# A change to a kernel

A Trainium2 kernel in Tile. Each change is traced through the code before it is run; then its result is given, and at the end why.

## The inputs

From the reference program:

~~~python
D_MODEL = 1024
BATCH = 1
SEQ = 256
DEPTH = 2
GRID_W = 64
CTX_LEN = 256
EPS = 1e-6
MLA_HEADS = 8
Q_LORA = 256
KV_LORA = 128
QK_NOPE = 64
QK_ROPE = 32
V_HEAD = 64
QK_HEAD = QK_NOPE + QK_ROPE
ROPE_BASE = 10000.0
Q_BLOCK = 128
FNET_GROUPS = 4
FNET_GROUP_DIM = 64
FNET_C = FNET_GROUPS * FNET_GROUP_DIM
CONV_C = 256
CONV_W = 31
N_BRANCH = 3
PEER_HEADS = 8
N_KEYS = 128
N_EXPERTS = N_KEYS * N_KEYS
D_KEY = 128
PEER_TOPK = 16
PEER_CHUNK = 128
KV_IN = KV_LORA + QK_ROPE
REST_SPLITS = [Q_LORA, Q_LORA + FNET_C, Q_LORA + FNET_C + 2 * CONV_C]
IN_COLS = KV_IN + Q_LORA + FNET_C + 2 * CONV_C + N_BRANCH * D_MODEL
HEAD_DIM = 64
N_HEADS = D_MODEL // HEAD_DIM
SWA_Q_HEADS = N_HEADS // 2
SWA_KV_HEADS = max(1, SWA_Q_HEADS // 4)
MOBA_HEADS = N_HEADS - SWA_Q_HEADS
SWA_WIDTH = SWA_Q_HEADS * HEAD_DIM
SWA_KV_WIDTH = SWA_KV_HEADS * HEAD_DIM
MOBA_WIDTH = MOBA_HEADS * HEAD_DIM
MIX_WIDTH = SWA_WIDTH + MOBA_WIDTH
SWA_WINDOW = 128
SWA_BLOCK = 128
MOBA_BLOCK = 256
def setup_inputs(seed=0):
    out = dict(first_inputs(seed))
    for name, value in second_inputs(seed + 1).items():
        if name != "x":
            out[name + "_2"] = value
    return out
def setup_inputs(seed=0):
    import zlib
    import numpy as np
    out = dict(_drawn_inputs(seed))
    spreads = {}
    factors = {'ctx': 3.669,
     'g_norm1': 6.839,
     'g_ckv': 8.0,
     'g_cq': 8.0,
     'g_qn': 8.0,
     'g_kn': 8.0,
     'b_dw': 6.181,
     'g_cln': 8.0,
     'b_cln': 8.0,
     'g_norm2': 4.405,
     'ada_b_2': 8.919,
     'mix_b_in_2': 20.298,
     'attn_sinks_2': 18.407,
     'group_gain_2': 22.096,
     'norm_pre_2': 6.517,
     'norm_post_2': 7.055}
    for name, (base, spread) in spreads.items():
        noise = np.random.default_rng([zlib.crc32(name.encode()), seed]).standard_normal(out[name].shape)
        drawn = base * np.exp(spread * noise) if base else spread * noise
        out[name] = __import__('jax').numpy.asarray(drawn.astype(out[name].dtype))
    for name, factor in factors.items():
        out[name] = (out[name] * factor).astype(out[name].dtype)
    return out
~~~

## The kernel

This version passes the check below. Parts that the changes do not touch are left out, as marked.

~~~python
import math
from contextlib import ExitStack, contextmanager
import numpy as np
import concourse.bass as bass
import concourse.bacc as bacc
import concourse.tile as tile
from concourse import mybir
from concourse.bass_utils import run_bass_kernel_spmd
F32 = mybir.dt.float32
F32R = mybir.dt.float32r
U32 = mybir.dt.uint32
I32 = mybir.dt.int32
AF = mybir.ActivationFunctionType
OP = mybir.AluOpType
AX = mybir.AxisListType
PSUM = bass.MemoryType.PSUM
DRAM = bass.MemoryType.DRAM
P = 128
D = 1024
T = 256
L = 2
EPS = 1e-6
NH = 8
QKH = 96
DFF = 2816
NF = DFF // P
NEG = -1e30
LOW = -3.0e38
STAIR = [16 // (i + 1) for i in range(16)]
NCAND = sum(STAIR)
SHIFT = 383
def _layout(parts):
    off, o = {}, 0
    for name, n in parts:
        off[name] = (o, o + n)
        o += n
    return off, o
VOFF, NV = _layout(
# ... lines 39 to 47 left out
COFF, NC = _layout(
# ... lines 49 to 53 left out
NCR = COFF["cs"][0]
def _constants():
    c = np.zeros((P, NC), np.float32)
    def put(name, a):
        a = np.asarray(a, np.float32)
        c[: a.shape[0], COFF[name][0] : COFF[name][0] + a.shape[1]] = a
# ... lines 60 to 65 left out
    col = np.tile(np.arange(64, dtype=np.float32), rows)
# ... lines 67 to 69 left out
    sgn = np.tile(np.concatenate([-np.ones(8), np.ones(8)]), 2)
# ... lines 71 to 80 left out
    at = 2 * np.pi * (np.outer(kt, kt) % T) / T
# ... lines 82 to 93 left out
def _blocks(w, cols=None):
    k, m = w.shape
    return w.reshape(k // P, P, m // P, P).transpose(2, 1, 0, 3)
def _pieces(w):
    k, m = w.shape
    return np.ascontiguousarray(
        w.reshape(k // P, P, m // P, P).transpose(2, 0, 1, 3).reshape(-1, 8, P, P).transpose(0, 2, 1, 3)
    )
def _col(v):
    return np.asarray(v).reshape(-1, P).T
def prepare(i):
# ... lines 105 to 110 left out
    def put(name, v):
        vecs[:, VOFF[name][0] : VOFF[name][1]] = v
# ... lines 113 to 139 left out
    def mod(w):
        n = w.shape[1] // 512
        w = w.reshape(2, 4, P, n, 2, T).transpose(3, 4, 0, 2, 1, 5)
        return np.ascontiguousarray(w).reshape(n * 4, P, 8, P)
# ... lines 144 to 179 left out
    return {k: np.ascontiguousarray(v) for k, v in a.items()}
def interleave(main, filler, ratio, drain=False):
    owed = 0.0
    for cost in main:
        owed += cost * ratio
        while owed > 0:
            c = next(filler, None)
            if c is None:
                owed = -1e18
                break
            owed -= c
    if drain:
        for _ in filler:
            pass
class Kernel:
    def __init__(self, tc, A, out, ctx, stop=None):
        self.tc, self.nc, self.A, self.out, self.ctx, self.stop = tc, tc.nc, A, out, ctx, stop
        self.n = 0
        self.filler = iter(())
    def fill(self, n):
        for _ in range(n):
            next(self.filler, None)
    def uid(self, s):
        self.n += 1
        return f"{s}_{self.n}"
    def pool(self, name, bufs=1, **k):
        return self.tc.tile_pool(name=name, bufs=bufs, reuse_waits="tile", **k)
    def t(self, pool, shape, tag, dt=F32, bufs=None):
        return pool.tile(shape, dt, name=self.uid(tag), tag=tag, bufs=bufs)
    def ps(self, tag):
        if tag == "ad":
            return self.t(self.psum0, [P, 512], tag, bufs=1)
        return self.t(self.psum, [P, 512], tag, bufs=self.psb[tag])
    @contextmanager
    def banks(self, **psb):
        with self.pool(self.uid("psum"), space=PSUM) as self.psum:
            self.psb = psb
            yield
    def v(self, name):
        a, b = VOFF[name]
        return self.vecs[:, a:b]
    def c(self, name):
        a, b = COFF[name]
        return self.consts[:, a:b]
    def cload(self, tile_, name, n=1):
        a = COFF[name][0]
        self.nc.sync.dma_start(tile_, self.A["consts"][:, a : a + tile_.shape[1]])
# ... lines 227 to 230 left out
        self.wp = e(self.pool("wp"))
# ... lines 232 to 259 left out
    def split(self, src, h, l):
        self.nc.scalar.activation(h, src, AF.Copy)
        self.nc.vector.tensor_sub(l, src, h.bitcast(F32))
    def raw(self, ap):
        r = self.t(self.wp, [P, 8, P], "raw", bufs=5)
        self.nc.sync.dma_start(r, ap)
        return r
    def piece(self, ap):
        r = self.raw(ap)
        h = self.t(self.wp, [P, 8, P], "wh", F32R, bufs=2)
        l = self.t(self.wp, [P, 8, P], "wl", F32R, bufs=2)
        self.split(r, h, l)
        return h, l
    def stream(self, name, first):
        state = {}
        def get(blk):
            p = blk // 8
            if state.get("p") != p:
                state["p"], state["t"] = p, self.piece(self.A[name][first + p])
            h, l = state["t"]
            return h[:, blk % 8], l[:, blk % 8]
        return get
    def mm3(self, out, wh, wl, xh, xl, start, stop):
        mm = self.nc.tensor.matmul
        mm(out, wh, xh, start=start, stop=False)
        mm(out, wh, xl, start=False, stop=False)
        mm(out, wl, xh, start=False, stop=stop)
    def linear(self, get, nk, ms, rhs, evac, n=T):
        for m in ms:
            blocks = [get(m * nk + k) if nk != 8 else None for k in range(0)]
            pss = [self.ps("mm") for _ in rhs]
            for k in range(nk):
                wh, wl = get(m * nk + k)
                for ps, (xh, xl) in zip(pss, rhs):
                    self.mm3(ps[:, :n], wh, wl, xh(k), xl(k), k == 0, k == nk - 1)
            evac(m, *[ps[:, :n] for ps in pss])
# ... lines 296 to 327 left out
    def gains(self, mod, s, g, gv, tag):
        o = self.t(self.sm, [P, 8], tag)
        self.nc.vector.scalar_tensor_tensor(o, mod[:, 8 * g : 8 * g + 8, s], 1.0, gv, op0=OP.add, op1=OP.mult)
        return o
    def sumsq_begin(self):
        return {"ps": self.ps("nm"), "n": 0}
    def sumsq_add(self, st, ap, last):
        nc = self.nc
        sq = self.t(self.sm, [P, T], "sq", bufs=3)
        nc.scalar.activation(sq, ap, AF.Square)
        nc.tensor.matmul(st["ps"][:, :T], self.ones, sq, start=st["n"] == 0, stop=last)
        st["n"] += 1
    def rstd_of(self, ps, n):
# ... lines 341 to 351 left out
        for i in range(2):
            nc.vector.tensor_scalar(dm[:, i, :], self.ident, r[:, i : i + 1], math.sqrt(n), op0=OP.mult, op1=OP.mult)
        rb = self.ps("sc")
        for i in range(2):
            nc.tensor.matmul(rb[:, i * P : (i + 1) * P], self.ones, dm[:, i, :], start=True, stop=True)
        return rb[:, :T]
    def rms(self, aps, n):
        st = self.sumsq_begin()
        for j, ap in enumerate(aps):
            self.sumsq_add(st, ap, j == len(aps) - 1)
        return self.rstd_of(st["ps"][:, :T], n)
    def scaled_split(self, x, rb, a, sh, h, l):
        nc = self.nc
        u = self.t(self.sm, [P, T], "nu", bufs=3)
        nc.vector.scalar_tensor_tensor(u, x, a, rb, op0=OP.mult, op1=OP.mult)
        if sh is None:
            nc.scalar.activation(h, u, AF.Copy)
            nc.vector.tensor_sub(l, u, h.bitcast(F32))
        else:
            nc.scalar.activation(h, u, AF.Identity, bias=sh)
            nc.vector.scalar_tensor_tensor(l, u, sh, h.bitcast(F32), op0=OP.add, op1=OP.subtract)
    def norm_mod(self, cols, a, sh, h, l):
        x = [self.xt[:, d, cols] for d in range(8)]
        rb = self.rms(x, D)
        for d in range(8):
            self.scaled_split(x[d], rb, a[:, d : d + 1], sh[:, d : d + 1], h(d), l(d))
    def qk_norm(self, pool, t, nh, ssq_extra=None):
        pass
# ... lines 380 to 395 left out
    def transpose_heads(self, src, dst, rows):
        nc = self.nc
        for h0 in (0, 4):
            pt = self.ps("tr")
            for j in range(4):
                nc.tensor.transpose(pt[:rows, j * P : (j + 1) * P], src[:, h0 + j, :], self.ident)
            src_v = pt[:rows, :].rearrange("p (a b) -> p a b", a=4)
            if h0 == 0:
                nc.scalar.activation(dst(h0), src_v, AF.Copy)
            else:
                nc.vector.tensor_copy(dst(h0), src_v)
    def kv_part(self, l, st):
# ... lines 408 to 414 left out
        for tt in range(2):
# ... lines 416 to 422 left out
            nc.vector.scalar_tensor_tensor(
                j32, kr[:, 0, :], 1.0, kr[:, 0, :], op0=OP.mult, op1=OP.mult, accum_out=ssr[:, 0:1]
            )
            nc.vector.tensor_tensor(kr[:, 0, :], kr[:, 0, :], self.gqk[:, 1, 64:96], op=OP.mult)
            if st["s"] == 0:
                self.rope(kr, tt, mp, 1)
            kt = self.t(mp, [P, 8, QKH], "kt", bufs=1)
            sq = self.t(mp, [P, 4, T], "w4", bufs=2).rearrange("p a b -> p (a b)")[:, 0:512].rearrange("p (h c) -> p h c", h=8)
            for half in range(2):
                pk = self.ps("sc")
                nc.tensor.matmul(
                    pk, cn[:, tt * P : (tt + 1) * P], wukv[:, half * 512 : half * 512 + 512], start=True, stop=True
                )
                pv = pk.rearrange("p (h c) -> p h c", h=4)
                hh = slice(4 * half, 4 * half + 4)
                nc.scalar.activation(self.vsb[:, tile_i, hh, :], pv[:, :, 64:128], AF.Copy)
                nc.scalar.activation(sq[:, hh, :], pv[:, :, 0:64], AF.Square)
                nc.vector.tensor_copy(kt[:, hh, 0:64], pv[:, :, 0:64])
            ss = self.t(mp, [P, 8], "ss", bufs=2)
            nc.vector.tensor_reduce(ss, sq, axis=AX.X, op=OP.add)
            nc.vector.tensor_scalar(ss, ss, ssr[:, 0:1], 1.0 / QKH, op0=OP.add, op1=OP.mult)
            nc.gpsimd.tensor_scalar(ss, ss, EPS, None, op0=OP.add)
            rk = self.t(mp, [P, 8], "rk", bufs=2)
            nc.gpsimd.tensor_tensor(rk, ss, self.nhalf[:, 0:8], op=OP.pow)
            nc.vector.tensor_tensor(
                kt[:, :, 0:64], kt[:, :, 0:64], rk.unsqueeze(2).to_broadcast([P, 8, 64]), op=OP.mult
            )
            nc.vector.tensor_tensor(
                kt[:, :, 0:64], kt[:, :, 0:64], self.gqk[:, 1, 0:64].unsqueeze(1).to_broadcast([P, 8, 64]), op=OP.mult
            )
            nc.vector.tensor_tensor(
                kt[:, :, 64:96], kr.to_broadcast([P, 8, 32]), rk.unsqueeze(2).to_broadcast([P, 8, 32]), op=OP.mult
            )
            self.transpose_heads(kt, lambda h0: self.kT[:QKH, h0 : h0 + 4, tile_i * P : (tile_i + 1) * P], QKH)
    def q_part(self, l, st):
        nc, mp = self.nc, self.mp
        cq = st["cq"]
        rb = self.rms([cq[:, 0], cq[:, 1]], 256)
        cn = cq
        wuq = []
        for j in range(2):
            w = self.t(self.wp, [P, 8, P], "raw", bufs=5).rearrange("p a b -> p (a b)")[:, 0:768]
            nc.sync.dma_start(w, self.A["wuq"][l][:, j])
            wuq.append(w)
        for j in range(2):
            nc.vector.scalar_tensor_tensor(
                cn[:, j], cq[:, j], self.v(f"gcq{l}")[:, j : j + 1], rb, op0=OP.mult, op1=OP.mult
            )
        qT = self.t(mp, [P, 8, T], "qT", bufs=1)
        for tt in range(2):
            q = self.t(mp, [P, 8, QKH], "kt", bufs=1)
            sq = self.t(mp, [P, 4, T], "w4", bufs=2).rearrange("p a b -> p (a b)")[:, 0:768].rearrange("p (h c) -> p h c", h=8)
            for half in range(2):
                pq = self.ps("sc")
                for j in range(2):
                    nc.tensor.matmul(
                        pq[:, :384], cn[:, j, tt * P : (tt + 1) * P], wuq[j][:, half * 384 : half * 384 + 384],
                        start=j == 0, stop=j == 1,
                    )
                hh = slice(4 * half, 4 * half + 4)
                pv = pq[:, :384].rearrange("p (h c) -> p h c", h=4)
                nc.scalar.activation(sq[:, hh, :], pv, AF.Square)
                nc.vector.tensor_copy(q[:, hh, :], pv)
            ss = self.t(mp, [P, 8], "ss", bufs=2)
            nc.vector.tensor_reduce(ss, sq, axis=AX.X, op=OP.add)
            nc.vector.tensor_scalar(ss, ss, 1.0 / QKH, EPS, op0=OP.mult, op1=OP.add)
            rq = self.t(mp, [P, 8], "rk", bufs=2)
            nc.gpsimd.tensor_tensor(rq, ss, self.nhalf[:, 0:8], op=OP.pow)
            nc.vector.tensor_tensor(q, q, rq.unsqueeze(2).to_broadcast([P, 8, QKH]), op=OP.mult)
            nc.vector.tensor_tensor(q, q, self.gqk[:, 0, :].unsqueeze(1).to_broadcast([P, 8, QKH]), op=OP.mult)
            if st["s"] == 0:
                self.rope(q[:, :, 64:96], tt, mp, 8)
            self.transpose_heads(q, lambda h0: qT[:QKH, h0 : h0 + 4, tt * P : (tt + 1) * P], QKH)
        return qT
    def attention(self, l, st):
        nc, mp = self.nc, self.mp
        qT = self.q_part(l, st)
        kts = [0, 1, 2, 3] if st["s"] == 0 else [2, 3]
        nk = len(kts) * P
        k0 = kts[0] * P
        scale = QKH ** -0.5
        aoh = self.t(mp, [P, 4, T], "aoh", F32R, bufs=1)
        aol = self.t(mp, [P, 4, T], "aol", F32R, bufs=1)
        st["ao"] = (aoh, aol)
        yield 6.0
        for hp in range(4):
            po = self.ps("nm")
            for h in (2 * hp, 2 * hp + 1):
                o0 = 64 * (h % 2)
                for qt in range(2):
                    sc = self.ps("sc")
                    nc.tensor.matmul(
                        sc[:, :nk], qT[:QKH, h, qt * P : (qt + 1) * P], self.kT[:QKH, h, k0 : k0 + nk], start=True, stop=True
                    )
                    p = self.softmax(mp, sc[:, :nk], nk, scale)
                    pt = self.ps("tr")
                    for j in range(len(kts)):
                        nc.tensor.transpose(pt[:, j * P : (j + 1) * P], p[:, j * P : (j + 1) * P], self.ident)
                    pT = self.t(mp, [P, 4, P], "pT", bufs=2)
                    nc.scalar.activation(pT.rearrange("p a b -> p (a b)")[:, :nk], pt[:, :nk], AF.Copy)
                    for j, kt in enumerate(kts):
                        nc.tensor.matmul(
                            po[o0 : o0 + 64, qt * P : (qt + 1) * P], self.vsb[:, kt, h, :], pT[:, j, :],
                            start=j == 0, stop=j == len(kts) - 1,
                        )
                    yield 2.0
            nc.scalar.activation(aoh[:, hp], po[:, :T], AF.Copy)
            nc.vector.tensor_sub(aol[:, hp], po[:, :T], aoh[:, hp].bitcast(F32))
    def softmax(self, pool, sc, nk, scale):
        nc = self.nc
        mx = self.t(self.sm, [P, 4], "mx", bufs=4)
        nc.vector.reduce_max(mx[:, 0:1], sc, axis=AX.X)
        nc.vector.tensor_scalar(mx[:, 1:2], mx[:, 0:1], -scale, None, op0=OP.mult)
        p = self.t(pool, [P, 512], "p", bufs=2)
        nc.scalar.activation(p[:, :nk], sc, AF.Exp, bias=mx[:, 1:2], scale=scale, accum_out=mx[:, 2:3])
        nc.vector.reciprocal(mx[:, 3:4], mx[:, 2:3])
        nc.vector.tensor_scalar(p[:, :nk], p[:, :nk], mx[:, 3:4], None, op0=OP.mult)
        return p
    def fnet(self, l, st):
        nc, mp = self.nc, self.mp
        zf = st["zf"]
        cs = self.t(mp, [P, 512], "p", bufs=2)[:, 0:T]
        self.cload(cs, "cs")
        ctn = self.t(mp, [P, 4, T], "w4", bufs=2)
        self.cload(ctn.rearrange("p a b -> p (a b)"), "ct")
        ab = self.t(mp, [P, 4, T], "w4", bufs=2).rearrange("p (a b) c -> p a b c", a=2)
        for cc in range(2):
            for tt in range(2):
                pz = self.ps("sc")
                nc.tensor.matmul(pz[:, :T], zf[:, cc, tt * P : (tt + 1) * P], cs, start=True, stop=True)
                nc.scalar.activation(ab[:, tt, cc, :], pz[:, :T], AF.Copy)
        fh = self.t(mp, [P, 2, T], "fh", F32R, bufs=1)
        fl = self.t(mp, [P, 2, T], "fl", F32R, bufs=1)
        st["f"] = (fh, fl)
        for cc in range(2):
            pf = self.ps("sc")
            for tt in range(2):
                for j in range(2):
                    nc.tensor.matmul(
                        pf[:, :T], ab[:, tt, cc, j * P : (j + 1) * P], ctn[:, 2 * j + tt, :],
                        start=tt == 0 and j == 0, stop=tt == 1 and j == 1,
                    )
            nc.scalar.activation(fh[:, cc], pf[:, :T], AF.Copy)
            nc.vector.tensor_sub(fl[:, cc], pf[:, :T], fh[:, cc].bitcast(F32))
        yield 8.0
    def conv(self, l, st):
        nc, mp = self.nc, self.mp
        u = st["u"]
        w = self.v(f"wdw{l}")
        acc = self.t(mp, [P, 2, T], "cacc", bufs=1)
        for cc in range(2):
            nc.vector.tensor_scalar(
                acc[:, cc], u[:, cc, 0:T], w[:, cc * 31 : cc * 31 + 1], self.v(f"bdw{l}")[:, cc : cc + 1],
                op0=OP.mult, op1=OP.add,
            )
        for k in range(1, 31):
            for cc in range(2):
                nc.vector.scalar_tensor_tensor(
                    acc[:, cc], u[:, cc, k : k + T], w[:, cc * 31 + k : cc * 31 + k + 1], acc[:, cc],
                    op0=OP.mult, op1=OP.add,
                )
            yield 0.7
        pm = self.ps("nm")
        for cc in range(2):
            nc.tensor.matmul(pm[:, :T], self.ones, acc[:, cc], start=cc == 0, stop=cc == 1)
        for cc in range(2):
            nc.vector.scalar_tensor_tensor(
                acc[:, cc], pm[:, :T], -1.0 / 256, acc[:, cc], op0=OP.mult, op1=OP.add
            )
        rb = self.rms([acc[:, 0], acc[:, 1]], 256)
        vh = self.t(mp, [P, 2, T], "vh", F32R, bufs=1)
        vl = self.t(mp, [P, 2, T], "vl", F32R, bufs=1)
        st["v"] = (vh, vl)
        for cc in range(2):
            g, b = self.v(f"gcln{l}")[:, cc : cc + 1], self.v(f"bcln{l}")[:, cc : cc + 1]
            y = self.t(self.sm, [P, T], "nu", bufs=3)
            nc.vector.scalar_tensor_tensor(y, acc[:, cc], g, rb, op0=OP.mult, op1=OP.mult)
            nc.vector.tensor_scalar(y, y, b, None, op0=OP.add)
            th = self.t(self.sm, [P, T], "sq", bufs=3)
            nc.scalar.activation(th, y, AF.Tanh, scale=0.5)
            nc.vector.scalar_tensor_tensor(y, th, 1.0, y, op0=OP.add, op1=OP.mult)
            nc.scalar.activation(vh[:, cc], y, AF.Copy, scale=0.5)
            nc.vector.scalar_tensor_tensor(
                vl[:, cc], y, 0.5, vh[:, cc].bitcast(F32), op0=OP.mult, op1=OP.subtract
            )
        yield 4.0
    def mixer(self, l):
        nc = self.nc
        with ExitStack() as es:
            es.enter_context(self.banks(mm=2, sc=2, tr=2, nm=1))
            mp = self.mp = es.enter_context(self.pool(f"mp{l}"))
            self.gqk = self.t(mp, [P, 2, QKH], "gqk")
            nc.sync.dma_start(
                self.gqk.rearrange("p a b -> p (a b)"), self.A["gqk"][l].rearrange("a b -> (a b)").partition_broadcast(P)
            )
            self.kT = self.t(mp, [P, 8, 512], "kT")
            self.vsb = self.t(mp, [P, 4, 8, 64], "vsb")
            sc, sx = {"s": 1}, {"s": 0}
            self.mix_in(l, sc, l == 0)
            if l == 0:
                interleave(self.mix_chain(l, sc), self.mix_gate(l, sc), 1.0, drain=True)
            self.mix_in(l, sx, True)
            def rest():
                if l == 0:
                    yield from self.mix_out(l, sc)
                yield from self.mix_gate(l, sx)
            interleave(self.mix_chain(l, sx), rest(), 1.4 if l == 0 else 1.0, drain=True)
            for _ in self.mix_out(l, sx):
                pass
    def mix_in(self, l, st, full):
        nc, mp = self.nc, self.mp
        s = st["s"]
        cols = slice(s * T, s * T + T)
        mod = self.mod1[l]
        a = self.gains(mod, s, 1, self.v(f"g1{l}"), f"ga{s}")
        h = self.t(mp, [P, 2, 8, T], "hs", F32R, bufs=2)
        self.norm_mod(cols, a, mod[:, 0:8, s], lambda d: h[:, 0, d], lambda d: h[:, 1, d])
        rhs = st["rhs"] = (lambda k: h[:, 0, k], lambda k: h[:, 1, k])
        st["ckv"] = self.t(mp, [P, T], "ckv", bufs=1)
        st["krT"] = self.t(mp, [32, T], "krT", bufs=1)
        win = st["win"] = self.stream("win", 33 * l)
        def e0(m, ps):
            nc.scalar.activation(st["ckv"], ps, AF.Copy)
        self.linear(win, 8, [0], [rhs], e0)
        kr = self.t(self.wp, [P, 8, P], "raw", bufs=5)[:, :, 0:32]
        nc.sync.dma_start(kr, self.A["wkr"][l])
        krh = self.t(self.wp, [P, 8, P], "wh", F32R, bufs=2)[:, :, 0:32]
        krl = self.t(self.wp, [P, 8, P], "wl", F32R, bufs=2)[:, :, 0:32]
        self.split(kr, krh, krl)
        pk = self.ps("mm")
        for k in range(8):
            self.mm3(pk[:32, :T], krh[:, k], krl[:, k], rhs[0](k), rhs[1](k), k == 0, k == 7)
        nc.scalar.activation(st["krT"], pk[:32, :T], AF.Copy)
        self.kv_part(l, st)
        if not full:
            return
        cq = st["cq"] = self.t(mp, [P, 2, T], "cq", bufs=1)
        zf = st["zf"] = self.t(mp, [P, 2, T], "zf", bufs=1)
        u = st["u"] = self.t(mp, [P, 2, T + 30], "u", bufs=1)
        nc.gpsimd.memset(u[:, :, 0:15], 0.0)
        nc.gpsimd.memset(u[:, :, T + 15 : T + 30], 0.0)
        tg = self.t(mp, [P, 4, T], "w4", bufs=2)[:, 0:2]
        def e1(m, ps):
            j = (m - 1) % 2
            if m < 3:
                nc.scalar.activation(cq[:, j], ps, AF.Copy)
            elif m < 5:
                nc.scalar.activation(zf[:, j], ps, AF.Copy)
            elif m < 7:
                nc.scalar.activation(tg[:, j], ps, AF.Tanh, scale=0.5)
                nc.vector.tensor_scalar(tg[:, j], tg[:, j], 0.5, 0.5, op0=OP.mult, op1=OP.add)
            else:
                nc.vector.tensor_tensor(u[:, j, 15 : 15 + T], ps, tg[:, j], op=OP.mult)
        self.linear(win, 8, range(1, 9), [rhs], e1)
    def mix_gate(self, l, st):
        st["zg"] = {}
        def e2(m, ps):
            z = st["zg"][m - 9] = self.t(self.mp, [P, T], "zg", bufs=24)
            self.nc.scalar.activation(z, ps, AF.Tanh, scale=0.5)
        for m in range(9, 33):
            self.linear(st["win"], 8, [m], [st["rhs"]], e2)
            self.fill(2)
            yield 2.6
    def mix_chain(self, l, st):
        cg, taps = self.conv(l, st), 30
        yield from self.fnet(l, st)
        for c in self.attention(l, st):
            yield c
            for _ in range(min(2, taps)):
                taps -= 1
                yield next(cg)
        yield from cg
    def mix_out(self, l, st):
        nc, mp = self.nc, self.mp
        s = st["s"]
        cols = slice(s * T, s * T + T)
        mod = self.mod1[l]
        m = self.t(mp, [P, 2, 8, T], "hs", F32R, bufs=2)
        wb = self.stream("wb", 8 * l)
        for d in range(8):
            acc = None
            for b, (act, k0, nk) in enumerate(((st["ao"], 0, 4), (st["f"], 4, 2), (st["v"], 6, 2))):
                ps = self.ps("mm")[:, :T]
                for k in range(nk):
                    wh, wl = wb(d * 8 + k0 + k)
                    self.mm3(ps, wh, wl, act[0][:, k], act[1][:, k], k == 0, k == nk - 1)
                t = self.t(self.sm, [P, T], "nu" if b == 0 else "sq", bufs=3)
                nc.vector.scalar_tensor_tensor(t, st["zg"][3 * d + b], 1.0, ps, op0=OP.add, op1=OP.mult)
                if acc is None:
                    acc = t
                else:
                    nc.vector.tensor_tensor(acc, acc, t, op=OP.add)
            nc.scalar.activation(m[:, 0, d], acc, AF.Copy, scale=0.5)
            nc.vector.scalar_tensor_tensor(
                m[:, 1, d], acc, 0.5, m[:, 0, d].bitcast(F32), op0=OP.mult, op1=OP.subtract
            )
            yield 2.6
        wo = self.stream("wout", 8 * l)
        def e3(d, ps):
            nc.vector.scalar_tensor_tensor(
                self.xt[:, d, cols], ps, mod[:, 16 + d, s : s + 1], self.xt[:, d, cols], op0=OP.mult, op1=OP.add
            )
        for d in range(8):
            self.linear(wo, 8, [d], [(lambda k: m[:, 0, k], lambda k: m[:, 1, k])], e3)
            yield 2.6
    def topk(self, l, tt, tp, qT, sk, gd):
        nc = self.nc
        cols = slice(tt * P, (tt + 1) * P)
        s = self.t(tp, [P, 16, P], "s", bufs=1)
        for hp in range(4):
            ps = self.ps("sc")
            for j in range(2):
                nc.tensor.matmul(
                    ps[:, j * 256 : (j + 1) * 256], qT[:, 2 * hp + j, cols], sk[:, 2 * hp + j, :], start=True, stop=True
                )
            nc.scalar.activation(s[:, 4 * hp : 4 * hp + 4, :], ps.rearrange("p (a b) -> p a b", a=4), AF.Copy)
        yield 1.0
        top = self.t(tp, [P, 16, 16], "top", bufs=1)
        idx = self.t(tp, [P, 16, 16], "idx", U32, bufs=1)
        for i in range(16):
            nc.vector.max(top[:, i, 0:8], s[:, i, :])
            nc.vector.max_index(idx[:, i, 0:8], top[:, i, 0:8], s[:, i, :])
            nc.vector.match_replace(s[:, i, :], top[:, i, 0:8], s[:, i, :], LOW)
            nc.vector.max(top[:, i, 8:16], s[:, i, :])
            nc.vector.max_index(idx[:, i, 8:16], top[:, i, 8:16], s[:, i, :])
            yield 1.1
        ix = self.t(tp, [P, 16, 16], "ix", bufs=1)
        nc.vector.tensor_copy(ix, idx)
        ixh = self.t(tp, [P, 8, 16], "ixh", bufs=1)
        tv = top.rearrange("p (h s) k -> p h s k", s=2)
        iv = ix.rearrange("p (h s) k -> p h s k", s=2)
        nc.vector.tensor_scalar(ixh, iv[:, :, 0, :], 128.0, None, op0=OP.mult)
        cand = self.t(tp, [P, 8, NCAND], "cand", bufs=1)
        eid = self.t(tp, [P, 8, NCAND], "eid", bufs=1)
        off = 0
        runs = []
        i = 0
        while i < 16:
            n = 1
            while i + n < 16 and STAIR[i + n] == STAIR[i]:
                n += 1
            runs.append((i, n, STAIR[i], off))
            off += n * STAIR[i]
            i += n
        for i, n, w, o in runs:
            for dst, a, b in ((cand, tv[:, :, 0, :], tv[:, :, 1, :]), (eid, ixh, iv[:, :, 1, :])):
                dv = dst[:, :, o : o + n * w].rearrange("p h (i j) -> p h i j", i=n)
                nc.vector.tensor_tensor(
                    dv, a[:, :, i : i + n].unsqueeze(3).to_broadcast([P, 8, n, w]),
                    b[:, :, 0:w].unsqueeze(2).to_broadcast([P, 8, n, w]), op=OP.add,
                )
        yield 4.0
        best = self.t(tp, [P, 8, 16], "best", bufs=1)
        pos = self.t(tp, [P, 8, 16], "pos", U32, bufs=1)
        for h in range(8):
            c = cand[:, h, :]
            nc.vector.max(best[:, h, 0:8], c)
            nc.vector.max_index(pos[:, h, 0:8], best[:, h, 0:8], c)
            nc.vector.match_replace(c, best[:, h, 0:8], c, LOW)
            nc.vector.max(best[:, h, 8:16], c)
            nc.vector.max_index(pos[:, h, 8:16], best[:, h, 8:16], c)
            yield 0.7
        gate = self.t(tp, [P, 8, 16], "gate", bufs=1)
        nc.vector.tensor_tensor(gate, best, best[:, :, 0:1].to_broadcast([P, 8, 16]), op=OP.subtract)
        nc.scalar.activation(gate, gate, AF.Exp)
        z = self.t(tp, [P, 8], "gz", bufs=1)
        nc.vector.tensor_reduce(z, gate, axis=AX.X, op=OP.add)
        nc.vector.reciprocal(z, z)
        nc.vector.tensor_tensor(gate, gate, z.unsqueeze(2).to_broadcast([P, 8, 16]), op=OP.mult)
        pf = self.t(tp, [P, 8, 16], "pf", bufs=1)
        nc.vector.tensor_copy(pf, pos)
        sel = self.t(tp, [P, 8, 16], "sel", bufs=1)
        junk = self.t(tp, [P, NCAND], "cj", bufs=2)
        for h in range(8):
            for k in range(16):
                nc.vector.scalar_tensor_tensor(
                    junk, self.c("iotac")[:, :NCAND], pf[:, h, k : k + 1], eid[:, h, :], op0=OP.is_equal, op1=OP.mult,
                    accum_out=sel[:, h, k : k + 1],
                )
                if k % 4 == 3:
                    yield 0.75
        si = self.t(tp, [P, P], "si", I32, bufs=1)
        nc.vector.tensor_copy(si, sel.rearrange("p h k -> p (h k)"))
        ii = self.t(tp, [P, P], "ii", I32, bufs=1)
        jj = self.t(tp, [P, P], "jj", I32, bufs=1)
        nc.vector.tensor_scalar(ii, si, 7, None, op0=OP.arith_shift_right)
        nc.vector.tensor_scalar(jj, si, 127, None, op0=OP.bitwise_and)
        fi = self.t(tp, [P, P], "fi", bufs=1)
        fj = self.t(tp, [P, P], "fj", bufs=1)
        nc.vector.tensor_copy(fi, ii)
        nc.vector.tensor_copy(fj, jj)
        pt = self.ps("sc")
        for n, a in enumerate((fi, fj, gate.rearrange("p h k -> p (h k)"))):
            nc.tensor.transpose(pt[:, n * P : (n + 1) * P], a, self.ident)
        ijg = self.t(tp, [P, 3, P], "ijg", bufs=1)
        nc.scalar.activation(ijg.rearrange("p a b -> p (a b)"), pt[:, 0:384], AF.Copy)
        yield 2.0
        iota = self.c("iota")
        for g in range(4):
            stg = self.t(tp, [P, P, 32], "stg", bufs=2)
            for q in range(8):
                oa = self.t(tp, [P, 4, P], "oa", bufs=2)
                ob = self.t(tp, [P, 4, P], "ob", bufs=2)
                pg = self.ps("sc")
                t0 = g * 32 + q * 4
                nc.vector.tensor_tensor(
                    oa, iota.unsqueeze(1).to_broadcast([P, 4, P]),
                    ijg[:, 0, t0 : t0 + 4].unsqueeze(2).to_broadcast([P, 4, P]), op=OP.is_equal,
                )
                for j in range(4):
# ... lines 833 to 835 left out
                    )
                    nc.tensor.matmul(pg[:, j * P : (j + 1) * P], oa[:, j], ob[:, j], start=True, stop=True)
                nc.scalar.activation(
                    stg[:, :, q * 4 : q * 4 + 4], pg.rearrange("p (t b) -> p b t", t=4), AF.Copy
# ... lines 840 to 842 left out
    def peer(self, l, budget):
        nc, A = self.nc, self.A
        nt = 512 if l == 0 else T
        ns = nt // T
        mod = self.mod1[l]
        gd = self.t(self.dram, [nt // 32, P, P, 32], f"gd{l}")
        ad = self.t(self.dram, [32, P, 4, nt], f"ad{l}")
        with ExitStack() as es:
            es.enter_context(self.banks(mm=3, sc=3, nm=1))
            pp = es.enter_context(self.pool(f"pp{l}"))
            h2h = self.t(pp, [P, 8, nt], "h2h", F32R)
            h2l = self.t(pp, [P, 8, nt], "h2l", F32R)
            with self.pool(f"tp{l}") as tp:
# ... lines 856 to 863 left out
                def eq(m, ps):
                    nc.scalar.activation(qT[:, m], ps, AF.Copy)
                self.linear(self.stream("wqry", 8 * l), 8, range(8), [rhs], eq, n=nt)
                ust = self.stream("ut", P * l)
                def ublock(b0):
                    a4 = self.t(pp, [P, 4, nt], "a4", bufs=2)
                    for j in range(4):
                        def eu(m, ps, j=j):
                            nc.scalar.activation(a4[:, j], ps, AF.Gelu_apprx_tanh)
                        self.linear(ust, 8, [b0 + j], [rhs], eu, n=nt)
                        yield a4
                def tk():
                    for tt in range(nt // P):
                        yield from self.topk(l, tt, tp, qT, sk, gd)
# ... lines 878 to 880 left out
                while not done and nb < 32:
                    for a4 in ublock(4 * nb):
                        owed = budget
                        while owed > 0:
                            c = next(tg, None)
                            if c is None:
                                done = True
                                break
                            owed -= c
                        self.fill(1 if l == 0 else 0)
                    nc.scalar.dma_start(ad[nb], a4)
                    nb += 1
                for _ in tg:
                    pass
            with self.pool(f"vp{l}") as vp:
                def prep(b):
# ... lines 897 to 902 left out
                    if b < nb:
                        a4 = self.t(pp, [P, 4, nt], "a4", bufs=2)
                        nc.sync.dma_start(a4, ad[b])
                        src = [a4] * 4
                    else:
                        src = ublock(4 * b)
                    for j, a4 in enumerate(src):
# ... lines 910 to 913 left out
                def ev(d, ps):
                    for s in range(ns):
                        cols = slice(s * T, s * T + T)
                        nc.vector.scalar_tensor_tensor(
                            self.xt[:, d, cols], ps[:, cols], mod[:, 40 + d, s : s + 1], self.xt[:, d, cols],
                            op0=OP.mult, op1=OP.add,
                        )
                    if d % 2 == 1:
                        self.fill(1)
# ... lines 923 to 934 left out
    def pre(self, l, j, pool):
        mod = self.mod2[l]
        a = self.gains(mod, 0, 3 * j + 1, self.v(f"npre{l}")[:, 8 * j : 8 * j + 8], "ga0")
        h = self.t(pool, [P, 2, 8, T], "h", F32R, bufs=1)
        self.norm_mod(slice(0, T), a, mod[:, 24 * j : 24 * j + 8, 0], lambda d: h[:, 0, d], lambda d: h[:, 1, d])
        return (lambda k: h[:, 0, k], lambda k: h[:, 1, k])
    def post(self, l, j, y, st, half):
        nc = self.nc
        g = self.t(self.sm, [P, 8], "gp")
        nc.vector.scalar_tensor_tensor(
            g, self.mod2[l][:, 24 * j + 16 : 24 * j + 24, 0], 0.5 if half else 1.0,
            self.v(f"npost{l}")[:, 8 * j : 8 * j + 8], op0=OP.mult, op1=OP.mult,
        )
        rb = self.rstd_of(st["ps"][:, :T], D)
        for d in range(8):
            u = self.t(self.sm, [P, T], "nu", bufs=3)
            nc.vector.scalar_tensor_tensor(u, y[:, d], g[:, d : d + 1], rb, op0=OP.mult, op1=OP.mult)
            nc.vector.tensor_tensor(self.xt[:, d, 0:T], self.xt[:, d, 0:T], u, op=OP.add)
    def ffn(self, l, j):
        nc = self.nc
        with self.banks(mm=4, sc=2, nm=1), self.pool(f"fp{l}{j}") as fp:
            rhs = self.pre(l, 2 * j, fp)
            ah = self.t(fp, [P, NF, T], "ah", F32R)
# ... lines 958 to 960 left out
            def e(m, ps):
                if m % 2 == 0:
                    sg["t"] = self.t(fp, [P, T], "sg", bufs=2)
                    nc.scalar.activation(sg["t"], ps, AF.Silu)
                else:
                    t, k = sg["t"], m // 2
                    nc.vector.tensor_tensor(t, ps, t, op=OP.mult)
                    nc.scalar.activation(ah[:, k], t, AF.Copy)
                    nc.vector.tensor_sub(al[:, k], t, ah[:, k].bitcast(F32))
                if m % 2:
                    self.fill(1)
# ... lines 972 to 974 left out
            def e2(d, ps):
                nc.vector.tensor_copy(y[:, d], ps)
                self.sumsq_add(st, ps, d == 7)
            self.linear(
                self.stream("wdn", (2 * l + j) * NF), NF, range(8), [(lambda k: ah[:, k], lambda k: al[:, k])], e2
            )
            self.post(l, 2 * j, y, st, True)
    def bias_tables(self, bp):
        nc = self.nc
# ... lines 984 to 989 left out
        for g, nm in ((0, "ohs"), (1, "ohm")):
            pb = self.ps("sc")
            oh = self.t(bp, [P, 384], "oh", bufs=2)
            self.cload(oh, nm)
            nc.tensor.matmul(pb[:8, :384], rb[:, 8 * g : 8 * g + 8], oh, start=True, stop=True)
            vv = self.t(bp, [8, 384], f"bv{g}")
            nc.scalar.activation(vv, pb[:8, :384], AF.Copy)
# ... lines 997 to 1007 left out
    def mixer2(self, l):
        nc = self.nc
        with self.banks(mm=2, sc=2, tr=2, nm=1), self.pool(f"xp{l}") as xp:
            sink = self.t(xp, [P, 8], "sink")
            nc.sync.dma_start(sink, self.A["sinks"][l].partition_broadcast(P))
# ... lines 1013 to 1017 left out
            def e(m, ps):
                b = bin_[:, m : m + 1]
                if m < 4 or 7 <= m < 11:
                    nc.scalar.activation(qT[:, m if m < 4 else m - 3], ps, AF.Identity, bias=b)
                elif m < 6 or 11 <= m < 15:
                    c = m - 4 if m < 6 else m - 9
                    for j in range(2):
                        sl = slice(64 * j, 64 * j + 64)
                        nc.vector.tensor_scalar(self.kbd[sl, c, j, :], ps[sl, :], b[sl, :], None, op0=OP.add)
                else:
                    c = 0 if m == 6 else m - 14
                    nc.scalar.activation(vT[:, c], ps, AF.Identity, bias=b)
                    pt = self.ps("tr")
# ... lines 1031 to 1038 left out
            for grp in range(2):
                st = None
                for ch in range(4 * grp, 4 * grp + 4):
                    kc = ch // 2 if ch < 4 else ch - 2
                    po = self.ps("mm")
                    for qt in range(2):
                        nk = P if qt == 0 else T
                        sc = self.ps("sc")
                        nc.tensor.matmul(
                            sc[:, : 2 * nk].rearrange("p (a b) -> p a b", a=2), qT[:, ch, qt * P : (qt + 1) * P],
                            self.kbd[:, kc, :, 0:nk], start=True, stop=True,
                        )
                        p = self.t(xp, [P, 2, T], "p2", bufs=2)
                        scv = sc[:, : 2 * nk].rearrange("p (a b) -> p a b", a=2)
                        nc.vector.scalar_tensor_tensor(
                            p[:, :, 0:nk], scv, scale, self.tab[:, 2 * ch : 2 * ch + 2, T - nk : T], op0=OP.mult, op1=OP.add
# ... lines 1055 to 1084 left out
                        for j in range(2):
                            if ch < 4:
                                vcol = vs[:, :, 0, 64 * (ch // 2) : 64 * (ch // 2) + 64]
                            else:
                                vcol = vs[:, :, ch - 3, 64 * j : 64 * j + 64]
                            for kt in range(nkt):
# ... lines 1091 to 1100 left out
            def e2(d, ps):
                nc.vector.tensor_copy(y[:, d], ps)
                self.sumsq_add(st2, ps, d == 7)
            self.linear(self.stream("wmo", 8 * l), 8, range(8), [(lambda k: yh[:, k], lambda k: yl[:, k])], e2)
            self.post(l, 1, y, st2, False)
    def dump(self):
        for d in range(8):
            self.nc.sync.dma_start(self.out[:, d], self.xt[:, d, 0 : self.out.shape[2]])
    def run(self):
        self.setup()
        def m0(groups):
            return self.adaln("wmod", 0, groups, self.mod1[0], self.cpad[0], self.v("b_mod0"), 2)
# ... lines 1113 to 1120 left out
        def fill(l):
            if l == 0:
                yield from self.adaln("wmod", 12, range(12), self.mod1[1], self.cpad[0], self.v("b_mod1"), 2)
            yield from self.adaln("ada", 18 * l, range(18), self.mod2[l], self.cpad[1], self.v(f"ada_b{l}"), 1)
# ... lines 1125 to 1136 left out
        with self.pool("bp") as bp:
            with self.banks(sc=2):
                self.bias_tables(bp)
            self.filler = fill(1)
# ... lines 1141 to 1147 left out
def build(arrays, stop=None):
    nc = bacc.Bacc("TRN2", target_bir_lowering=False, num_devices=1)
    A = {
        n: nc.dram_tensor(f"in_{n}", a.shape, mybir.dt.from_np(a.dtype), kind="ExternalInput").ap()
        for n, a in arrays.items()
    }
    out = nc.dram_tensor("out_0", (P, 8, T if stop is None else 512), F32, kind="ExternalOutput").ap()
    with tile.TileContext(nc) as tc, ExitStack() as ctx:
        Kernel(tc, A, out, ctx, stop).run()
    return nc
def kernel(**inputs):
    arrays = prepare(inputs)
    nc = build(arrays)
    r = run_bass_kernel_spmd(nc, [{f"in_{n}": a for n, a in arrays.items()}], core_ids=[0])
    y = np.asarray(r.results[0]["out_0"])
    return np.ascontiguousarray(y.transpose(2, 1, 0).reshape(1, T, D))
~~~

## The check

Each version is built for the chip and then run in the instruction-level simulator with its race detector on. The run must end, and the outputs must be finite and agree with the reference within bounds. A version can fail by a data race, a semaphore race, a deadlock, NaN or inf, wrong values, a read of memory that it has not written, or a refusal by the build. The simulator fills memory that was never written with NaN and refuses most reads of bytes that still belong to an earlier tile. Tile gives a tile its slot at its first write; tiles of one tag take their slots in the order in which the code first writes them, while other ready work may be reordered; a deadlock over slots is found when the kernel is built.

## Change 1, to the kernel above

~~~diff
--- before.py
+++ after.py
@@ -620,13 +620,13 @@
             sc, sx = {"s": 1}, {"s": 0}
             self.mix_in(l, sc, l == 0)
             if l == 0:
-                interleave(self.mix_chain(l, sc), self.mix_gate(l, sc), 1.0, drain=True)
+                interleave(self.mix_chain(l, sc), self.mix_gate(l, sc), 0.0, drain=True)
             self.mix_in(l, sx, True)
             def rest():
                 if l == 0:
                     yield from self.mix_out(l, sc)
                 yield from self.mix_gate(l, sx)
-            interleave(self.mix_chain(l, sx), rest(), 1.4 if l == 0 else 1.0, drain=True)
+            interleave(self.mix_chain(l, sx), rest(), 0.0*(1.4 if l == 0 else 1.0), drain=True)
             for _ in self.mix_out(l, sx):
                 pass
     def mix_in(self, l, st, full):
~~~

### Trace

1. The diff, hunk by hunk.
   - First `interleave`: ratio 1.0 becomes 0.0 for `mix_chain(l, sc)` against `mix_gate(l, sc)`, at l = 0 only. Tags touched: zg (24), raw (5), wh/wl (2), mm (2 banks).
   - Second `interleave`: ratio 1.4 or 1.0 becomes 0.0 for `mix_chain(l, sx)` against `rest()`. Tags touched: fh, fl, vh, vl, aoh, aol (1 each), nu and sq (3 each), hs (2), banks sc (2), nm (1), mm (2).
   - No shape, index or operand changes.

2. What does ratio 0.0 do? `owed += cost * ratio` stays 0.0, so `while owed > 0` never runs. With `drain=True`, `for _ in filler` runs after the last step of main. Code order is therefore all of main, then all of the filler. Nothing is dropped.

3. First call, l = 0. `mix_chain(0, sc)` is traced whole, then gates m = 9..32. The stream `win` holds p = 8 after `mix_in`, and m = 9 fetches p = 9, as it should. The gates write 24 zg tiles into 24 slots. They read the first hs tile, and `mix_in(sx)` takes the second hs slot afterwards. No chain tile waits for a gate, so this part closes.

4. Second call, l = 0. Here `rest()` begins with `mix_out(l, sc)`, which reads `st["ao"]`, `st["f"]`, `st["v"]` of sc. Each of these sits in a bufs=1 tag. `mix_chain(l, sx)` writes new tiles of the same tags. Are the old values overwritten? No: a slot is handed over only after every accessor of the old tile, so the sx writes wait for the d = 7 matmuls of `mix_out(sc)`. The question becomes one of waiting.

5. Before the change: fnet(sx) yields 8.0, owed = 11.2, and five d-steps of 2.6 follow, leaving -1.8. The attention's 6.0 adds 8.4, giving 6.6, and three more d-steps follow. All eight d-steps come before any aoh(sx) write and before conv's end. fh(sx) is still coded ahead of them, and it holds both sc banks through `pf`. The d-steps need mm, raw, wh/wl, nu, sq and hs. The two raw tiles of `wuq` may be stuck, but three remain. The sq tiles of q_part's `rms` need only cq and the nm bank. So reordering resolves that version.

6. After the change: all d-steps of `mix_out(sc)` follow the end of conv(sx). The attention yields 1 + 16 = 17 times. At two taps each, the 30 taps are used after 15 yields, and `yield from cg` then runs conv's tail. That tail does `y = self.t(self.sm, [P, T], "nu", bufs=3)` twice (cc = 0, 1) and takes `th` from sq twice.

7. Can `mix_out(sc)` overtake that tail? Its d = 0, b = 0 tile is `"nu" if b == 0`, coded after y0 and y1. First writes within a tag keep code order, so y0 must be written first. y0's write reads `rb` from `self.rms`, which takes an nm bank and then `rb = self.ps("sc")`.

8. Are those banks obtainable? In fnet(sx), `pf` for cc = 0 and cc = 1 fills both sc banks, each read by the writes of `fh[:, cc]` and `fl[:, cc]`. fh(sx) waits for the slot of fh(sc). Later sc tiles, q_part's and conv's, queue behind. The single nm bank is likewise tied up by `po`, whose release needs `aoh[:, hp]`, in turn waiting for aoh(sc).

9. Could `mix_out(sc)` finish its reads without its nu tile? The b = 0 group fills one mm bank and b = 1 the second. Both are released only by `scalar_tensor_tensor(t, ...)` into nu or sq. The nu write is barred by step 7, and sq is barred similarly by conv's `th`. b = 2 gets no mm bank, so the d = 7 matmuls that read f and ao never come.

10. The loop closes: fh(sx) → `mix_out(sc)` d = 7 → mm bank → nu tile of d = 0 → y0 of conv(sx) → rb in sc → `pf` release → fh(sx). No choice of ready work breaks it, for every edge is a data edge, a slot or the order within a tag.

11. Layer 1: `rest()` has only the gates of sx, whose tiles main does not wait for, so it adds no cycle. The left-out parts of rstd_of, kv_part and run need no guess, as the bank request in rstd_of is printed.

12. Weighing: no race or wrong value precedes the cycle, since Tile orders all slot reuse. The cycle is certain at layer 0 and should be found while the kernel is built. The forecast is a deadlock over slots.

Verdict before the run: it deadlocks (chance of passing: 4 in 100).

### Result

The version deadlocked.

~~~text
DeadlockException: Deadlock detected!
Tile wh_743_3487 (needed by I-3489, InstActivation from kernel.py::261) is waiting for a slot of tag 'wh' of pool 'wp' (bufs=2); all of that tag's slots are held by wh_725_3401, wh_734_3444.
Tile fh_587_2844 (needed by I-2851, InstActivation from kernel.py::565) is waiting for a slot of tag 'fh' of pool 'mp0' (bufs=1); all of that tag's slots are held by fh_159_763.
Tile sc_598_2876 (needed by I-2877, InstMatmult from kernel.py::356) is waiting for a slot of tag 'sc' of pool 'psum_46' (bufs=2); all of that tag's slots are held by sc_589_2846, sc_590_2853.
Tile mm_730_3429 (needed by I-3430, InstMatmult from kernel.py::284) is waiting for a slot of tag 'mm' of pool 'psum_46' (bufs=2); all of that tag's slots are held by mm_723_3398, mm_728_3419.
Tile raw_769_3614 (needed by I-3615, InstDMACopy from kernel.py::265) is waiting for a slot of tag 'raw' of pool 'wp' (bufs=5); all of that tag's slots are held by raw_599_2879, raw_600_2881, raw_742_3485, raw_751_3528, raw_760_3571.
If the tiles on a line above must be live at the same time, raise bufs= for their tag or give some of them another tag.
  line 1160, in kernel: nc = build(arrays)
  line 1155, in build: with tile.TileContext(nc) as tc, ExitStack() as ctx:
~~~

## Trying a fix

Step 10 found this loop: fh_587 waits for fh_159, sc_598 for the two `pf` banks sc_589 and sc_590, and mm_730 for mm_723 and mm_728. `mix_out(l, sc)` must be coded before `mix_chain(l, sx)` rewrites the single-slot tags; both ratios can stay 0.0.

~~~diff
--- before.py
+++ after.py
@@ -623,7 +623,8 @@
                 interleave(self.mix_chain(l, sc), self.mix_gate(l, sc), 0.0, drain=True)
             self.mix_in(l, sx, True)
+            if l == 0:
+                for _ in self.mix_out(l, sc):
+                    pass
             def rest():
-                if l == 0:
-                    yield from self.mix_out(l, sc)
                 yield from self.mix_gate(l, sx)
             interleave(self.mix_chain(l, sx), rest(), 0.0*(1.4 if l == 0 else 1.0), drain=True)
~~~

All readers of fh, fl, vh, vl, aoh and aol of sc now precede their successors in code. For hs, h of sx and m of sc fill the two slots, since the gates are done with h of sc. The 24 zg tiles of sc are read before those of sx come. No space is added. The remaining risk is what the left-out `adaln` holds between fills across the longer chain, which is likely little. Chance of passing: 92 in 100.

The patched version passed the check.

The run confirms the loop's cure with both ratios still at 0.0; it was not run on a chip. `mix_out(l, sc)` leaves the filler: its code, which change 1 had put whole behind the chain of sx, now stands whole in front of it. "must be coded before `mix_chain(l, sx)` rewrites" is too strong: in the first kernel the d-steps follow `fh` of sx and pass. Coming before conv's tail is what matters there. The forecast on `adaln` guesses at left-out lines. Layer 1 needs no mend.

## Why change 1 failed

Two orders of Tile decide the case, and both are among its stated behaviours: first writes within one tag keep code order, and a slot passes on only after the last use of its earlier tile. A filler that reads a single-slot tile may stand after the code that rewrites it, but not when its own scratch tiles queue behind scratch tiles that wait for that rewrite. Ratio 1.4 kept all eight d-steps ahead of conv's tail.

On a chip. The build stops while the instructions are being ordered, so no program exists and nothing reaches a chip.

The trace in hindsight. Steps 6, 7, 9 and 10 decided it, with what step 8 says of the two `sc` banks. The message shows the waits on `fh`, `sc` and `mm`; the link through `nu` and `sq` is an order within a tag, read from the code.

Step 8 is false in "The single nm bank is likewise tied up by `po`, whose release needs `aoh[:, hp]`". No `po` of sx can be written yet: it needs qT, qT needs `cn`, and `cn` needs the `rb` of q_part's `rms`, which has no slot. The message lists no wait on `nm`. The loop does not need that claim.

The counts in steps 5 and 6 hold: 11.2 - 13.0 = -1.8, then 6.6 and three more d-steps; 17 attention yields, with the 30 taps used up after 15. Step 11's view that layer 1 is free of the cycle is borne out by the patched version, which keeps ratio 0.0 there and passes. Step 3's view of the first call is borne out in the same way.

To carry over. When an interleave ratio or trace order changes, check each filler that last reads a tile whose slot the chain needs again: the scratch tiles it uses up to that read must not queue behind scratch tiles that themselves wait for the chain's write into that slot.
